# Two-stage transformer with mixed attention, convolutions and adaptive normalisation, weights streamed

A Trainium2 kernel in raw Bass, and a series of changes to it. Each change is traced through the code, then its result is given.

The kernel runs a plan of stages (`norm`, `in1`, `att1`, `out`, `up`, `down`, `final`, `mods`, `in2`, `att2`) on activations held in X, first for one block type and then for a second one modulated by MOD. Weight units stream through a ring of four slots; ACT and DVE split each unit into high and low parts, and PE forms each product with a weight unit from three matmuls. PE results go to alternating halves of PSUM, one half per token, and `S.evac` counts tokens that have been emptied, while `S.units_done` counts weight units consumed. The Pool computes the modulation sums into MOD from its own stream, counted by `S.mod_sums`. Work buffers share one arena at fixed offsets, so reuse of its bytes is ordered by the counting semaphores.

## The inputs

The reference program's inputs, by name, type and shape:

~~~text
x: float32 [1, 256, 1024]
norm_mix_g: float32 [2, 1024]
w_in: float32 [2, 1024, 2832]
conv_w: float32 [2, 31, 256]
conv_b: float32 [2, 256]
conv_ln_g: float32 [2, 256]
conv_ln_b: float32 [2, 256]
moba_out_g: float32 [2, 256]
gla_gate_w: float32 [2, 16, 256]
gla_gate_b: float32 [2, 256]
gla_out_g: float32 [2, 512]
w_out: float32 [2, 1024, 1024]
norm_ffn_g: float32 [2, 1024]
ffn_w_up: float32 [2, 1024, 5632]
ffn_conv_w: float32 [2, 3, 5632]
ffn_conv_b: float32 [2, 5632]
ffn_w_down: float32 [2, 2816, 1024]
final_g: float32 [1024]
c_2: float32 [1, 1024]
ctx_2: float32 [1, 256, 1024]
c_ctx_2: float32 [1024]
w_ada_2: float32 [2, 1024, 9216]
b_ada_2: float32 [2, 9216]
norm_g_2: float32 [2, 3, 1024]
w_ffn_up_2: float32 [2, 2, 1024, 5632]
w_ffn_down_2: float32 [2, 2, 2816, 1024]
w_in_2: float32 [2, 1024, 2304]
w_out_2: float32 [2, 1024, 1024]
qk_norm_g_2: float32 [2, 4, 64]
na_rpb_2: float32 [2, 8, 15, 31]
wa_sink_2: float32 [2, 8]
~~~

## The kernel

This version passes the check below. Parts that the changes do not touch are left out, as marked.

~~~python
from contextlib import ExitStack
import numpy as np
import concourse.bass as bass
from concourse import mybir
F32 = mybir.dt.float32
F32R = mybir.dt.float32r
I32 = mybir.dt.int32
ALU = mybir.AluOpType
ACT = mybir.ActivationFunctionType
AX = mybir.AxisListType
P = 128
D = 1024
KT = D // P
SEQ = 256
CTX = 256
DEPTH = 2
FF = 2816
FT = FF // P
PAIRS = FT // 2
TAPS = 31
HALO = TAPS - 1
CHUNK = 32
NCH = SEQ // CHUNK
RING = 4
AHEAD = 3
UNIT = 1024
ADA_RING = 2
N_MOD = 9
MODS = N_MOD * KT
ADA_UNITS = DEPTH * MODS
HALVINGS = 10
EPS = 1e-6
LN_EPS = 1e-5
BIG = -1e30
MIX_COLS = 2832
G_COL = 2304
_par = {}
_n = 0
def _col(name, n):
    global _n
    _par[name] = _n
    _n += n
# ... lines 43 to 60 left out
N_PAR = _n
# ... lines 62 to 65 left out
N_CONST = _n
class Stage:
    def __init__(self, kind, n_units, at, l=0, N=SEQ, blk=0, which=0, m0=0, pairs=0, ffn=0, gate=None, n=0,
                 last=False):
        self.kind, self.n_units = kind, n_units
        self.l, self.N, self.blk, self.which = l, N, blk, which
        self.m0, self.pairs, self.ffn, self.gate = m0, pairs, ffn, gate
        self.n, self.last = n, last
        self.u = at["u"]
        self.tok = at["tok"]
        self.h = at["h"]
        self.rs = at["rs"]
        self.sq = at["sq"]
        self.sa = at["sa"]
        self.nm = at["nm"]
        self.ia = at["ia"]
        self.hid = at["hid"]
        self.grp = at["grp"]
        self.sunk = at["sunk"]
class Group:
    def __init__(self, i, tok, nk, q, k, v, scale=1.0, mask=None, sink=None, sinks=None, si=0, out=None, yi=0,
                 dst=None):
        self.i, self.tok, self.nk, self.scale = i, tok, nk, scale
        self.q, self.k, self.v, self.mask = q, k, v, mask
        self.sink, self.sinks, self.si = sink, sinks, si
        self.out, self.yi, self.dst = out, yi, dst
class Counter:
    def __init__(self):
        self.steps = 0
        self.last = None
def make_plan():
    c = dict(u=0, tok=0, h=0, rs=0, sq=0, sa=0, nm=0, ia=0, hid=0, grp=0, sunk=0)
    stages = []
    def add(kind, units=0, more=(), **kw):
        stages.append(Stage(kind, units, c, **kw))
        c["u"] += units
        for name, n in dict(more).items():
            c[name] += n
    def ffn(l, N, blk, which=0, gate=None):
        groups = [PAIRS] if N == SEQ else [6, 5]
        m0 = 0
        for g in groups:
            add("up", units=4 * g, more=dict(tok=g, hid=g), l=l, N=N, blk=blk, m0=m0, pairs=g, ffn=which)
            add("down", units=2 * g, more=dict(tok=2), l=l, N=N, blk=blk, m0=m0, pairs=g, gate=gate, ffn=which)
            m0 += g
    def norm(l, N, blk, which):
        if blk == 2:
            add("mods", l=l, which=which)
        add("norm", more=dict(tok=1, h=8, rs=1, sq=1, sa=1, nm=1), l=l, N=N, blk=blk, which=which)
    for l in range(DEPTH):
        norm(l, SEQ, 1, 0)
        add("in1", units=23, more=dict(tok=6, ia=1), l=l)
        add("att1", more=dict(tok=11, h=8, rs=3, sq=3, grp=4), l=l)
        add("out", units=8, more=dict(tok=2), l=l, N=SEQ, blk=1)
        norm(l, SEQ, 1, 1)
        ffn(l, SEQ, 1)
    add("final", more=dict(tok=1, rs=1, sq=1, sa=1), l=0, N=SEQ, blk=1)
    for l in range(DEPTH):
        last = l == DEPTH - 1
        n2 = SEQ if last else SEQ + CTX
        norm(l, SEQ + CTX, 2, 0)
        ffn(l, SEQ + CTX, 2, 0, 0)
        norm(l, SEQ + CTX, 2, 1)
        add("in2", units=18, more=dict(tok=5, ia=4), l=l, last=last)
        n = 4 * 2 * 2 * (n2 // SEQ)
        add("att2", more=dict(tok=1 + 4 + 8 + n, rs=1, grp=n, sunk=n // 2), l=l, last=last)
        add("out", units=8, more=dict(tok=2), l=l, N=n2, blk=2, gate=1)
        norm(l, n2, 2, 2)
        ffn(l, n2, 2, 1, 2)
    return stages, c
PLAN, TOTAL = make_plan()
QB_ORDER = np.concatenate([np.arange(64) + 64 * h for t in range(4) for h in (t, t + 4)])
def bcast_last(ap, n):
    return ap.unsqueeze(2).to_broadcast([ap.shape[0], ap.shape[1], n])
def bcast_mid(ap, n):
    return ap.unsqueeze(1).to_broadcast([ap.shape[0], n, ap.shape[1]])
def flat(ap):
    return ap.rearrange("p a b -> p (a b)")
def qk_cols(st):
    q_tiles = (SEQ if st.last else SEQ + CTX) // P
    return [(t, tt) for t in range(8) for tt in range(q_tiles)] + [(t, tt) for t in range(8, 13) for tt in range(4)]
def up_loop(eng, st, split, post):
    for j in range(4):
        split(st.u + j)
    def macro(k, more):
        for j in range(4):
            split(st.u + 4 * (1 + k) + j, more)
            post(j, st.tok + k, k + more)
    turns = (st.pairs - 1) // 2
    if turns > 1:
        with eng.Fori(0, turns) as i:
            for k in range(2):
                macro(k, 2 * i)
    else:
        for k in range(2 * turns):
            macro(k, 0)
    for k in range(2 * turns, st.pairs - 1):
        macro(k, 0)
    for j in range(4):
        post(j, st.tok + st.pairs - 1, st.pairs - 1)
class Semaphores:
    def __init__(self, new):
# ... lines 168 to 172 left out
        self.w_lo = new("w_lo")
        self.units_done = new("units_done")
        self.mod_halves = new("mod_halves")
        self.mod_sums = new("mod_sums")
        self.evac = new("evac")
        self.gain_ready = new("gain_ready")
        self.squared_a = new("squared_a")
        self.squared = new("squared")
        self.stats = new("stats")
        self.var = new("var")
        self.log_var = new("log_var")
        self.rstd0 = new("rstd0")
        self.rstd = new("rstd")
# ... lines 186 to 234 left out
def build_kernel(nc, xT, ctxT, wstream, adastream, par, const, imask, cond, outT):
    with ExitStack() as ctx:
        def sb(name, shape, dt=F32):
            return ctx.enter_context(nc.sbuf_tensor(name, shape, dt))
        X = sb("X", [P, KT, 512])
# ... lines 240 to 245 left out
        PROD = sb("PROD", [P, 2, UNIT])
        PAR = sb("PAR", [P, N_PAR])
        CON = sb("CON", [P, N_CONST])
        MASKI = sb("MASKI", [P, P], I32)
        MOD = sb("MOD", [P, DEPTH, MODS, 2])
        GAIN = sb("GAIN", [P, 3, KT, 2])
        GATE = sb("GATE", [P, 3, KT, 2])
        SC = sb("SC", [P, 2, D])
        AT = sb("AT", [P, 8, P])
        V_ = sb("V_", [P, 112])
        L_ = sb("L_", [P, 112])
        R0 = sb("R0", [P, 112])
        T_ = sb("T_", [P, 112])
        RS = sb("RS", [P, 112])
        NM = sb("NM", [P, 2, 2])
        SM = sb("SM", [P, 2, 2])
        RI = sb("RI", [P, 2, 2])
        ES = sb("ES", [P, 2, 2])
        ARENA = 64 * 1024
        base = (nc.sbuf_base + 31) // 32 * 32
        arena = sb("arena", [P, ARENA // 4])
        def at(name, off, shape, dt=F32):
            size = 4 * int(np.prod(shape[1:]))
            assert off + size <= ARENA, (name, off, size)
            return nc.alloc_sbuf_tensor_at(name, shape, dt, offset=base + off)
        K = 1024
        HID_hi = at("HID_hi", 0, [P, 12 * 512], F32R)
        HID_lo = at("HID_lo", 24 * K, [P, 12 * 512], F32R)
        U = at("U", 48 * K, [P, 4, SEQ])
        SG = at("SG", 52 * K, [P, 2 * 512])
        HF = at("HF", 56 * K, [P, 2 * 512])
        SQ = at("SQ", 48 * K, [P, KT, 512])
        TMP = at("TMP", 16 * K, [P, KT, 512])
        Q = at("Q", 0, [P, 8, 512])
        KM = at("KM", 16 * K, [P, 5, 512])
        V = at("V", 26 * K, [P, 4, 640])
        PR = at("PR", 36 * K, [P, 2, 2, 512])
        PTS = at("PTS", 44 * K, [P, 2, 2, 512])
        SQ2 = at("SQ2", 36 * K, [P, 13, 512])
        BT = at("BT", 52 * K, [P, 48, 64])
        ROT = at("ROT", 36 * K, [P, 5, SEQ])
        QG = at("QG", 4 * K, [P, 2, SEQ])
        KG = at("KG", 6 * K, [P, 2, SEQ])
        KD = at("KD", 8 * K, [P, 2, SEQ])
        OM = at("OM", 10 * K, [P, 2, SEQ])
        AC = at("AC", 12 * K, [P, 2, SEQ])
        SGM = at("SGM", 14 * K, [P, 2, SEQ])
        HC = at("HC", 52 * K, [P, 2, HALO + SEQ])
        GG = at("GG", 55 * K, [P, SEQ])
        VG = at("VG", 56 * K, [P, 2, 512])
        SR = at("SR", 60 * K, [P, 4, SEQ])
        ST = at("ST", 36 * K, [P, NCH, 2, P])
        EG = at("EG", 30 * K, [P, 2, SEQ])
        EN = at("EN", 32 * K, [P, 2, SEQ])
        ED = at("ED", 34 * K, [P, 2, SEQ])
        Z = at("Z", 20 * K, [P, 2, SEQ])
        LA = at("LA", 14 * K, [P, 2, SEQ])
        GS = at("GS", 22 * K, [P, 2, SEQ])
        KDT = at("KDT", 44 * K, [P, 2, SEQ])
        OG = at("OG", 22 * K, [P, 4, SEQ])
        Y = at("Y", 0, [P, 8, SEQ])
        TMPA = at("TMPA", 52 * K, [P, 2, SEQ])
        SQA = at("SQA", 44 * K, [P, 8, SEQ])
        psum = [ctx.enter_context(nc.psum_tensor(f"half{i}", [P, 4, 512], F32)) for i in range(2)]
        def ps(tok):
            return psum[tok % 2]
        S = Semaphores(lambda name: ctx.enter_context(nc.semaphore(name)))
        raw_in, ada_in = S.raw_in, S.ada_in
        def con(name, n):
            o = _par["c_" + name]
            return CON[:, o:o + n]
        def par1(name, i=0, rows=slice(0, P)):
            o = _par[name] + i
            return PAR[rows, o:o + 1]
        ident = con("ident", 128)
        N_LOADS = 6
        def gain_of(st, kt, half):
            if st.blk == 1:
                return par1(("mix_g", "ffn_g")[st.which] + str(st.l), kt)
            return GAIN[:, st.which, kt, half:half + 1]
        def shift_of(st, kt, half):
            return MOD[:, st.l, 3 * st.which * KT + kt, half:half + 1]
        def wait(eng, sem, value):
            if isinstance(value, int) and value <= 0:
                return
            eng.wait_ge(sem, value)
# ... lines 332 to 369 left out
        def halves(N):
            return range(N // SEQ)
# ... lines 372 to 380 left out
            def load(slot, unit, lo_needed):
                wait(sp, S.w_lo, lo_needed)
                sp.dma_start(W_raw[:, slot, :], wstream[bass.ds(unit * P, P), :]).then_inc(raw_in[slot], 16)
# ... lines 384 to 395 left out
        def _(pool):
# ... lines 397 to 400 left out
            def column_tile(slot, l, t, i, row):
# ... lines 402 to 412 left out
                pool.tensor_tensor(sums[:, bass.ds(2 * MODS * l + 2 * t, 2)], PROD[:, :, 0], PROD[:, :, 1], ALU.add)\
                    .then_inc(S.mod_sums, 1)
                pool.wait_ge(S.mod_sums, n)
                if row is not None:
                    pool.dma_start(A_raw[:, slot, :], adastream[row, :]).then_inc(ada_in[slot], 16)
# ... lines 418 to 430 left out
        def _(pe):
            def three(out, wl, wh, xl, xh, start, stop):
                pe.matmul(out, wl, xh, start=start, stop=False, skip_group_check=True)
                pe.matmul(out, wh, xl, start=False, stop=False, skip_group_check=True)
                return pe.matmul(out, wh, xh, start=False, stop=stop, skip_group_check=True)
            def open_token(tok):
                wait(pe, S.evac, tok - 1)
            def feat_unit(ub, m, tok, q, N, h_wait):
                slot = (ub) % RING
                pe.wait_ge(S.w_lo, ub + 1 + 4 * m)
                for t in range(2):
                    for k in range(4):
                        kt = 4 * (q % 2) + k
                        if h_wait is not None:
                            wait(pe, S.h_ready, h_wait(kt))
                        c = slice(256 * k + 128 * t, 256 * k + 128 * t + 128)
                        mm = three(ps(tok)[:, 2 * (q // 2) + t, 0:N], W_lo[:, slot, c], W_hi[:, slot, c],
                                   H_lo[:, kt, 0:N], H_hi[:, kt, 0:N], kt == 0, kt == KT - 1)
                mm.then_inc(S.units_done, 1)
            def feat_macro(ub, m, tok, N, h_wait=None):
                open_token(tok)
                for q in range(4):
                    feat_unit(ub + q, m, tok, q, N, h_wait if q < 2 else None)
# ... lines 454 to 465 left out
            def three_t(out, kt, tk, slot, w, start=None, stop=None):
                start = (kt == 0) if start is None else start
                stop = (kt == KT - 1) if stop is None else stop
                pe.matmul(out, H_lo[:, kt, tk], W_hi[:, slot, w], start=start, stop=False, skip_group_check=True)
                pe.matmul(out, H_hi[:, kt, tk], W_lo[:, slot, w], start=False, stop=False, skip_group_check=True)
                product.last = pe.matmul(out, H_hi[:, kt, tk], W_hi[:, slot, w], start=False, stop=stop,
                                         skip_group_check=True)
            def last_of_unit():
                product.last.then_inc(S.units_done, 1)
            def stats(tok, cols, rhs, width):
                for c, blocks in enumerate(cols):
                    for i, b in enumerate(blocks):
                        mm = pe.matmul(ps(tok)[:, 0, width * c:width * c + width], b, rhs,
                                       start=(i == 0), stop=(i == len(blocks) - 1), skip_group_check=True)
                mm.then_inc(S.stats, 1)
            def spread(tok, st_rs, outs):
                pe.wait_ge(S.rstd, st_rs + 1)
                for out, src, rep in outs:
                    if rep == P:
                        mm = pe.transpose(out, src.to_broadcast([P, P]), ident)
                    for h in range(2 if rep == 64 else 0):
                        mm = pe.matmul(out[64 * h:64 * h + 64], src[:, h:h + 1].to_broadcast([P, 64]), ident,
                                       start=True, stop=True, skip_group_check=True)
                return mm
            def norm(st):
                tok = st.tok
                tts = st.N // P
                open_token(tok)
                pe.wait_ge(S.squared_a, st.sa + 1)
                for kt in range(KT):
                    if kt == KT // 2:
                        pe.wait_ge(S.squared, st.sq + 1)
                    for tt in range(tts):
                        mm = pe.matmul(ps(tok)[:, 0, tt:tt + 1], SQ[:, kt, P * tt:P * tt + P], con("ones", 1),
                                       start=(kt == 0 and tt == 0), stop=(kt == KT - 1), skip_group_check=True)
                mm.then_inc(S.stats, 1)
                mm = spread(tok, st.rs, [(ps(tok)[:, 1, P * tt:P * tt + P], RS[:, tt:tt + 1], P)
                                         for tt in range(tts)])
                mm.then_inc(S.rstd_b, 1)
            def in1(st):
                tok = st.tok
                hw = lambda kt: st.h - 8 + kt + 1
# ... lines 508 to 522 left out
            def scores(g):
                open_token(g.tok)
                for h in range(2):
                    b = slice(64 * h, 64 * h + 64)
                    mm = pe.matmul(ps(g.tok)[:, h, 0:g.nk], g.q[b], g.k[b], start=True, stop=True,
                                   skip_group_check=True)
                mm.then_inc(S.scores, 1)
            def probs_t(g):
                pe.wait_ge(S.probs, g.i + 1)
                for h in range(2):
                    for kb in range(g.nk // P):
                        mm = pe.transpose(ps(g.tok)[:, 2 + h, P * kb:P * kb + P],
                                          PR[:, g.i % 2, h, P * kb:P * kb + P], ident)
                mm.then_inc(S.probsT, 1)
            def weighted(g):
                pe.wait_ge(S.probsT_sb, g.i + 1)
                for h in range(2):
                    n = g.nk // P
                    for kb in range(n):
                        mm = pe.matmul(ps(g.tok)[64 * h:64 * h + 64, 0, 0:P], g.v(h, kb),
                                       PTS[:, g.i % 2, h, P * kb:P * kb + P], start=(kb == 0), stop=(kb == n - 1),
                                       skip_group_check=True)
                mm.then_inc(S.pv, 1)
            def groups(gs):
                scores(gs[0])
                for i, g in enumerate(gs):
                    probs_t(g)
                    if i + 1 < len(gs):
                        scores(gs[i + 1])
                    weighted(g)
            def att1(st):
# ... lines 554 to 615 left out
                mm.then_inc(S.mu, 1)
                pe.wait_ge(S.squared, st.sq + 1)
                stats(tok, [[SQA[:, t, P * tt:P * tt + P] for t in range(2)] for tt in range(2)],
                      con("ones", 1), 1)
# ... lines 620 to 640 left out
            def out_proj(st):
                wait(pe, S.h_ready, st.h)
                pe.wait_ge(S.evac, st.tok)
                for m in range(2):
                    feat_macro(st.u + 4 * m, 0, st.tok + m, st.N)
            def up(st):
                hw = lambda kt: st.h - 8 + kt + 1
                def macro(m_tok, ub, m, evac_base):
                    wait(pe, S.evac, evac_base)
                    for q in range(4):
                        feat_unit(ub + q, m, m_tok, q, st.N, None)
# ... lines 652 to 680 left out
            def in2(st):
                nq = SEQ if st.last else 512
                hw = lambda kt: st.h - 8 + kt + 1
                feat_macro(st.u, 0, st.tok, nq, hw)
                feat_macro(st.u + 4, 0, st.tok + 1, nq)
                feat_macro(st.u + 8, 0, st.tok + 2, 512)
                open_token(st.tok + 3)
                token_macro(st.u + 12, st.tok + 3, 512, 2)
                tok = st.tok + 4
                open_token(tok)
                for q in range(2):
                    u = st.u + 16 + q
                    pe.wait_ge(S.w_lo, u + 1)
                    for k in range(4):
                        kt = 4 * q + k
                        c = slice(256 * k, 256 * k + P)
                        three(ps(tok)[:, 0, :], W_lo[:, u % RING, c], W_hi[:, u % RING, c],
                              H_lo[:, kt, :], H_hi[:, kt, :], kt == 0, kt == KT - 1)
                    for tt in range(4):
                        for k in range(4):
                            kt = 4 * q + k
                            three_t(ps(tok)[:, 1, P * tt:P * tt + P], kt, slice(P * tt, P * tt + P), u % RING,
                                    slice(256 * k + P, 256 * k + 256), start=(kt == 0 and tt == 0))
                    last_of_unit()
            def att2(st):
                l, tok = st.l, st.tok
                nq = SEQ if st.last else 512
                open_token(tok)
                pe.wait_ge(S.in_act, st.ia)
                cols = qk_cols(st)
                stats(tok, [[SQ2[:, t, P * tt:P * tt + P]] for t, tt in cols], con("two", 2), 2)
                pe.wait_ge(S.rstd, st.rs + 1)
                for b, tiles in enumerate(((0, 4), (4, 8), (8, 12), (12, 13))):
                    tk = tok + 1 + b
# ... lines 715 to 743 left out
        def _(act):
            def split(ub, m=0):
                v = ub + AHEAD
                if v >= TOTAL["u"]:
                    return
                act.wait_ge(raw_in[v % RING], 16 * (v // RING + 1) + 16 * m)
                wait(act, S.units_done, ub + 4 * m)
                act.activation(W_hi[:, v % RING, :], W_raw[:, v % RING, :], ACT.Copy).then_inc(S.w_hi, 1)
            def done(n):
                act.wait_ge(S.units_done, n)
            def rstd0(rs, n):
                act.wait_ge(S.var, rs + 1)
                act.activation(L_[:, 0:n], V_[:, 0:n], ACT.Ln).then_inc(S.log_var, 1)
                act.wait_ge(S.log_var, rs + 1)
                act.activation(R0[:, 0:n], L_[:, 0:n], ACT.Exp, scale=-0.5).then_inc(S.rstd0, 1)
            def norm(st):
                N = st.N
                h = KT // 2
                after_final = st.blk == 2 and st.l == 0 and st.which == 0
                wait(act, S.evac, st.tok - (0 if after_final else 1))
                act.activation(SQ[:, 0:h, 0:N], X[:, 0:h, 0:N], ACT.Square).then_inc(S.squared_a, 1)
                wait(act, S.evac, st.tok)
                act.activation(SQ[:, h:KT, 0:N], X[:, h:KT, 0:N], ACT.Square).then_inc(S.squared, 1)
                rstd0(st.rs, N // P)
                if st.kind == "final":
                    return
                if st.blk == 2:
                    act.wait_ge(S.gain_ready, 3 * st.l + st.which + 1)
                for kt in range(KT):
                    act.wait_ge(S.scaled, 8 * st.nm + kt + 1)
                    if st.blk == 1:
                        act.activation(H_hi[:, kt, 0:N], TMP[:, kt, 0:N], ACT.Copy).then_inc(S.h_hi, 1)
                    else:
                        for hf in halves(N):
                            c = slice(SEQ * hf, SEQ * hf + SEQ)
                            a = act.activation(H_hi[:, kt, c], TMP[:, kt, c], ACT.Identity,
                                               bias=shift_of(st, kt, hf))
                        a.then_inc(S.h_hi, 1)
            def exps(g):
                act.wait_ge(S.negmax, g.i + 1)
                b = g.i % 2
                for h in range(2):
                    a = act.activation(PR[:, b, h, 0:g.nk], ps(g.tok)[:, h, 0:g.nk], ACT.Exp,
                                       bias=NM[:, b, h:h + 1], scale=g.scale, accum_out=SM[:, b, h:h + 1])
                a.then_inc(S.probs_exp, 1)
                if g.sink is not None:
                    for h in range(2):
                        a = act.activation(ES[:, b, h:h + 1], g.sink(h), ACT.Exp, bias=NM[:, b, h:h + 1])
                    a.then_inc(S.sink_exp, 1)
            def probs_t(g):
                act.wait_ge(S.probsT, g.i + 1)
                act.activation(PTS[:, g.i % 2, :, 0:g.nk], ps(g.tok)[:, 2:4, 0:g.nk], ACT.Copy)\
                   .then_inc(S.probsT_sb, 1)
            def y_part(g):
                if g.out is None:
                    return
                act.wait_ge(S.pv, g.i + 1)
                act.activation(H_hi[g.out], ps(g.tok)[:, 0, 0:P], ACT.Copy).then_inc(S.y_hi, 1)
            def groups(gs, extra=()):
                extra = list(extra)
# ... lines 804 to 813 left out
            def in1(st):
                l, tok, u = st.l, st.tok, st.u
                for j in range(st.n_units):
                    split(u + j)
                    if j == 4:
                        done(u + 4)
                        act.activation(SGM[:, :, :], ps(tok)[:, 2:4, 0:SEQ], ACT.Sigmoid).then_inc(S.sig, 1)
                done(u + 23)
                act.activation(SR[:, :, :], ps(tok + 5)[:, :, 0:SEQ], ACT.Silu).then_inc(S.in_act, 1)
            def att1(st):
                l = st.l
                act.wait_ge(S.gate_logits, l + 1)
                for t in range(2):
                    act.activation(Z[:, t, :], ps(st.tok)[:, 0, SEQ * t:SEQ * t + SEQ], ACT.Abs,
                                   bias=par1(f"gate_b{l}", t)).then_inc(S.gate_abs, 1)
                act.wait_ge(S.gate_abs, 2 * (l + 1))
                act.activation(EG[:, :, :], Z[:, :, :], ACT.Exp, scale=-1.0).then_inc(S.gate_e, 1)
                act.wait_ge(S.gate_e, l + 1)
                act.activation(EN[:, :, :], EG[:, :, :], ACT.Ln, bias=1.0).then_inc(S.gate_l, 1)
                def decay():
                    act.wait_ge(S.gate_d, l + 1)
                    act.activation(EG[:, :, :], GS[:, :, :], ACT.Exp, scale=1.0 / 16).then_inc(S.gate_exps, 1)
                    act.activation(EN[:, :, :], GS[:, :, :], ACT.Exp, scale=-1.0 / 16).then_inc(S.gate_exps, 1)
                    act.activation(ED[:, :, :], Z[:, :, :], ACT.Exp, scale=1.0 / 16).then_inc(S.gate_exps, 1)
                groups(groups1(st), [decay])
                act.wait_ge(S.centered, l + 1)
                act.activation(SQA[:, 0:2, :], AC[:, :, :], ACT.Square).then_inc(S.squared, 1)
                rstd0(st.rs, 2)
                act.wait_ge(S.evac, st.tok + 5)
                act.activation(SQA[:, 2:4, :], OM[:, :, :], ACT.Square).then_inc(S.squared, 1)
                rstd0(st.rs + 1, 8)
                act.wait_ge(S.evac, st.tok + 8)
                act.activation(SQA[:, 4:8, :], OG[:, :, :], ACT.Square).then_inc(S.squared, 1)
                rstd0(st.rs + 2, 8)
                act.wait_ge(S.ln_out, l + 1)
# ... lines 849 to 851 left out
                act.wait_ge(S.ln_act, l + 1)
                act.activation(H_hi[:, 0:2, 0:SEQ], Y[:, 0:2, :], ACT.Copy).then_inc(S.mix_hi, 1)
                act.wait_ge(S.mix_y, 2 * l + 1)
                act.activation(H_hi[:, 2:4, 0:SEQ], Y[:, 2:4, :], ACT.Copy).then_inc(S.mix_hi, 1)
                act.wait_ge(S.mix_y, 2 * l + 2)
                act.activation(H_hi[:, 4:8, 0:SEQ], Y[:, 4:8, :], ACT.Copy).then_inc(S.mix_hi, 1)
            def plain(st):
                for j in range(st.n_units):
                    split(st.u + j)
            def up(st):
                N = st.N
                if st.blk == 1:
                    def post(j, t, m):
# ... lines 865 to 876 left out
                        if j == 2:
                            act.wait_ge(S.hid_f32, st.hid + m + 1)
                            act.activation(HID_hi[:, bass.ds(512 * m, 512)], HF[:, 0:512], ACT.Copy)\
                               .then_inc(S.hid_hi, 1)
# ... lines 881 to 891 left out
            def in2(st):
                u, tok = st.u, st.tok
                nq = SEQ if st.last else 512
                ends = {4: (0, 4, nq), 8: (4, 8, nq), 12: (8, 12, 512)}
                def square(j):
                    a, b, n = ends[j]
                    done(u + j)
                    act.activation(SQ2[:, a:b, 0:n], ps(tok + j // 4 - 1)[:, :, 0:n], ACT.Square)\
                       .then_inc(S.in_act, 1)
                for j in range(st.n_units):
                    split(u + j)
                    if j in ends:
                        square(j)
                done(u + 18)
                act.activation(SQ2[:, 12, :], ps(tok + 4)[:, 0, :], ACT.Square).then_inc(S.in_act, 1)
            def att2(st):
                rstd0(st.rs, 2 * len(qk_cols(st)))
                groups(groups2(st))
# ... lines 910 to 919 left out
        def _(dve):
            count = Counter()
            def split(ub, m=0):
                v = ub + AHEAD
                if v >= TOTAL["u"]:
                    return
                dve.wait_ge(S.w_hi, v + 1 + 4 * m)
                dve.tensor_tensor(W_lo[:, v % RING, :], W_raw[:, v % RING, :], W_hi[:, v % RING, :].bitcast(F32),
                                  ALU.subtract).then_inc(S.w_lo, 1)
            def step(ins):
                count.steps += 1
                ins.then_inc(S.dve_step, 1)
                dve.wait_ge(S.dve_step, count.steps)
            def rstd(rs, src, n, size, eps):
                dve.wait_ge(S.stats, rs + 1)
                dve.tensor_scalar(V_[:, 0:n], src, 1.0 / size, eps, ALU.mult, ALU.add).then_inc(S.var, 1)
                dve.wait_ge(S.rstd0, rs + 1)
                step(dve.scalar_tensor_tensor(T_[:, 0:n], R0[:, 0:n], -0.5, R0[:, 0:n], ALU.mult, ALU.mult))
                step(dve.tensor_tensor(T_[:, 0:n], T_[:, 0:n], V_[:, 0:n], ALU.mult))
                dve.scalar_tensor_tensor(RS[:, 0:n], T_[:, 0:n], 1.5, R0[:, 0:n], ALU.add, ALU.mult)\
                   .then_inc(S.rstd, 1)
            def release(sem, value):
                dve.wait_ge(sem, value)
                dve.sem_inc(S.evac, 1)
            def norm(st):
                N, tok = st.N, st.tok
                if st.blk == 2:
                    dve.wait_ge(S.gain_ready, 3 * st.l + st.which + 1)
                rstd(st.rs, ps(tok)[:, 0, 0:N // P], N // P, D, EPS)
                dve.wait_ge(S.rstd_b, st.sq + 1)
                wait(dve, S.evac, st.tok)
                if st.kind == "final":
                    for kt in range(KT):
                        a = dve.scalar_tensor_tensor(X[:, kt, 0:N], X[:, kt, 0:N], par1("final_g", kt),
                                                     ps(tok)[:, 1, 0:N], ALU.mult, ALU.mult)
                    a.then_inc(S.evac, 1)
                    return
                def scale(kt):
                    for hf in halves(N):
                        c = slice(SEQ * hf, SEQ * hf + SEQ)
                        a = dve.scalar_tensor_tensor(TMP[:, kt, c], X[:, kt, c], gain_of(st, kt, hf),
                                                     ps(tok)[:, 1, c], ALU.mult, ALU.mult)
                    a.then_inc(S.scaled, 1)
                def low(kt):
                    dve.wait_ge(S.h_hi, 8 * st.nm + kt + 1)
                    for hf in halves(N):
                        c = slice(SEQ * hf, SEQ * hf + SEQ)
                        if st.blk == 1:
                            a = dve.tensor_tensor(H_lo[:, kt, c], TMP[:, kt, c], H_hi[:, kt, c].bitcast(F32),
                                                  ALU.subtract)
                        else:
                            a = dve.scalar_tensor_tensor(H_lo[:, kt, c], TMP[:, kt, c], shift_of(st, kt, hf),
                                                         H_hi[:, kt, c].bitcast(F32), ALU.add, ALU.subtract)
                    a.then_inc(S.h_ready, 1)
                for kt in range(KT):
                    scale(kt)
                    if kt:
                        low(kt - 1)
                release(S.scaled, 8 * st.nm + 8)
                low(KT - 1)
            def done(n):
                dve.wait_ge(S.units_done, n)
            def maxima(g):
                dve.wait_ge(S.scores, g.i + 1)
                b = g.i % 2
                sc = ps(g.tok)[:, 0:2, 0:g.nk]
                if g.mask is not None:
                    w = g.mask.shape[2]
                    step(dve.tensor_tensor(ps(g.tok)[:, 0:2, 0:w], ps(g.tok)[:, 0:2, 0:w], g.mask, ALU.add))
                if g.sink is None and g.scale == 1.0:
                    dve.tensor_reduce(NM[:, b, :], sc, AX.X, ALU.max, negate=True).then_inc(S.negmax, 1)
                else:
                    step(dve.tensor_reduce(NM[:, b, :], sc, AX.X, ALU.max, negate=True))
                    if g.sink is None:
                        dve.tensor_scalar(NM[:, b, :], NM[:, b, :], g.scale, None, ALU.mult).then_inc(S.negmax, 1)
                    else:
                        step(dve.tensor_scalar(ES[:, b, :], g.sinks, -1.0, None, ALU.mult))
                        dve.tensor_tensor(NM[:, b, :], NM[:, b, :], ES[:, b, :], ALU.min).then_inc(S.negmax, 1)
            def normalise(g):
                dve.wait_ge(S.probs_exp, g.i + 1)
                b = g.i % 2
                if g.sink is not None:
                    dve.wait_ge(S.sink_exp, g.si + 1)
                    step(dve.tensor_tensor(SM[:, b, :], SM[:, b, :], ES[:, b, :], ALU.add))
                step(dve.reciprocal(RI[:, b, :], SM[:, b, :]))
                for h in range(2):
                    a = dve.tensor_scalar(PR[:, b, h, 0:g.nk], PR[:, b, h, 0:g.nk], RI[:, b, h:h + 1], None, ALU.mult)
                a.then_inc(S.probs, 1)
            def result(g):
                if g.out is None:
                    dve.wait_ge(S.pv, g.i + 1)
                    dve.tensor_copy(g.dst, ps(g.tok)[:, 0, 0:P]).then_inc(S.evac, 1)
                else:
                    dve.wait_ge(S.y_hi, g.yi + 1)
                    dve.tensor_tensor(H_lo[g.out], ps(g.tok)[:, 0, 0:P], H_hi[g.out].bitcast(F32), ALU.subtract)\
                       .then_inc(S.evac, 1)
# ... lines 1016 to 1078 left out
            def att1(st):
# ... lines 1080 to 1083 left out
                for t in range(2):
                    b = par1(f"gate_b{l}", t)
                    dve.tensor_scalar(LA[:, t, :], lg[:, t, :], b, 0.0, ALU.add, ALU.min).then_inc(S.gate_min, 1)
                release(S.gate_min, 2 * (l + 1))
                def cumulate():
# ... lines 1089 to 1097 left out
                def decay():
                    dve.wait_ge(S.gate_exps, 3 * (l + 1))
                    dve.tensor_tensor(KD[:, :, :], KG[:, :, :], ED[:, :, :], ALU.mult)
                    dve.scalar_tensor_tensor(flat(QG[:, :, :]), flat(QG[:, :, :]), 0.125, flat(EG[:, :, :]), ALU.mult,
                                             ALU.mult)
                    dve.tensor_tensor(KG[:, :, :], KG[:, :, :], EN[:, :, :], ALU.mult).then_inc(S.gla_in, 1)
# ... lines 1104 to 1182 left out
            def out_proj(st):
                for j in range(8):
                    split(st.u + j)
                    if j == 4:
                        update(st, st.tok, 0, st.u + 4)
                update(st, st.tok + 1, 1, st.u + 8)
            def down(st):
                n = st.pairs
                for j in range(2 * n):
                    split(st.u + j)
                    if j == n:
                        update(st, st.tok, 0, st.u + n)
                update(st, st.tok + 1, 1, st.u + 2 * n)
            def up(st):
                N = st.N
                if st.blk == 1:
                    def post(j, t, m):
                        if j == 0:
                            o = _par[f"ffn_conv{st.l}"]
                            for k in (1, 2):
                                for b in range(4):
                                    if k == 1:
                                        dve.wait_ge(S.biased, 4 * (st.hid) + 4 * m + b + 1)
                                    else:
                                        dve.wait_ge(S.conv1, 4 * (st.hid) + 4 * m + b + 1)
                                    c = o + 4 * b + 16 * m + 2 - k
                                    a = dve.scalar_tensor_tensor(U[:, b, k:SEQ], ps(t)[:, b, 0:SEQ - k],
# ... lines 1210 to 1213 left out
                        if j == 2:
                            dve.wait_ge(S.silued, st.hid + m + 1)
                            dve.tensor_tensor(HF[:, 0:512], SG[:, 0:512], U[:, 2:4, :].rearrange("p a b -> p (a b)"),
                                              ALU.mult).then_inc(S.hid_f32, 1)
                        if j == 3:
                            dve.wait_ge(S.hid_hi, st.hid + m + 1)
                            c = bass.ds(512 * m, 512)
                            dve.tensor_tensor(HID_lo[:, c], HF[:, 0:512], HID_hi.bitcast(F32)[:, c], ALU.subtract)\
                               .then_inc(S.hid_ready, 1)
                else:
                    def post(j, t, m):
                        if j == 1:
                            dve.wait_ge(S.silued, st.hid + m + 1)
                            wait(dve, S.hid_ready, st.hid + m)
                            dve.tensor_tensor(HF[:, 0:2 * N].rearrange("p (a b) -> p a b", a=2),
                                              SG[:, 0:2 * N].rearrange("p (a b) -> p a b", a=2),
                                              ps(t)[:, 2:4, 0:N], ALU.mult).then_inc(S.evac, 1)
                        if j == 3:
                            dve.wait_ge(S.hid_hi, st.hid + m + 1)
                            c = bass.ds(2 * N * m, 2 * N)
                            dve.tensor_tensor(HID_lo[:, c], HF[:, 0:2 * N], HID_hi.bitcast(F32)[:, c], ALU.subtract)\
                               .then_inc(S.hid_ready, 1)
                up_loop(dve, st, split, post)
            def mods(st):
                l, w = st.l, st.which
                a = 3 * KT * w
                dve.wait_ge(S.mod_sums, MODS * l + a + 3 * KT)
                o = _par[f"b_ada{l}"] + a
                m = MOD[:, l, a:a + 3 * KT, :]
                step(dve.tensor_tensor(m, m, bcast_last(PAR[:, o:o + 3 * KT], 2), ALU.add))
                o = _par[f"norm_g{l}"] + KT * w
                step(dve.tensor_scalar(GAIN[:, w, :, :], m[:, KT:2 * KT, :], 1.0, None, ALU.add))
                dve.tensor_tensor(GAIN[:, w, :, :], GAIN[:, w, :, :], bcast_last(PAR[:, o:o + KT], 2), ALU.mult)
                dve.tensor_scalar(GATE[:, w, :, :], m[:, 2 * KT:, :], 1.0 if w == 1 else 0.5, None, ALU.mult)\
                    .then_inc(S.gain_ready, 1)
            def in2(st):
                u, tok = st.u, st.tok
                nq = SEQ if st.last else 512
                for j in range(st.n_units + 1):
                    if j < st.n_units:
                        split(u + j)
                    if j in (4, 8, 12):
                        dve.wait_ge(S.in_act, st.ia + j // 4)
                        m = j // 4 - 1
                        dst = (Q[:, 0:4, 0:nq], Q[:, 4:8, 0:nq], KM[:, 0:4, :])[m]
                        dve.tensor_copy(dst, ps(tok + m)[:, :, 0:(nq if m < 2 else 512)]).then_inc(S.evac, 1)
                    if j == 16:
                        done(u + 16)
                        dve.tensor_copy(V[:, :, 0:512], ps(tok + 3)[:, :, :]).then_inc(S.evac, 1)
                    if j == 18:
                        dve.wait_ge(S.in_act, st.ia + 4)
                        dve.tensor_copy(KM[:, 4, :], ps(tok + 4)[:, 0, :])
                        dve.tensor_copy(V[:, :, 512:640], ps(tok + 4)[:, 1, :].rearrange("p (t n) -> p t n", t=4))\
                           .then_inc(S.evac, 1)
# ... lines 1268 to 1312 left out
def _constants():
    C_ = np.zeros((P, N_CONST), np.float32)
    def put(name, a):
        o = _par["c_" + name]
        a = a.reshape(a.shape[0], -1)
        C_[:a.shape[0], o:o + a.shape[1]] = a
# ... lines 1319 to 1331 left out
    put("reset", np.tile(k[None] % CHUNK != 0, (P, 1)))
# ... lines 1333 to 1344 left out
def _columns(v):
    return v.reshape(-1, P).T
def _parameters(a):
    out = np.zeros((P, N_PAR), np.float32)
    def put(name, v):
        o = _par[name]
        out[:v.shape[0], o:o + v.shape[1]] = v
# ... lines 1352 to 1375 left out
    def unit(block):
        n = block.shape[0] // P
        out[at[0]].reshape(P, n, UNIT // n)[:] = block.reshape(n, P, UNIT // n).transpose(1, 0, 2)
        at[0] += 1
    def columns(w):
        for c in range(0, w.shape[1], 256):
            for kh in range(2):
                unit(w[512 * kh:512 * kh + 512, c:c + 256])
# ... lines 1384 to 1412 left out
def kernel(**inputs):
# ... lines 1414 to 1431 left out
    args = [nc.dram_tensor(n, v.shape, _mybir.dt.from_np(v.dtype), kind="ExternalInput").ap()
            for n, v in arrays.items()]
    args.append(nc.dram_tensor("outT", (P, KT, SEQ), F32, kind="ExternalOutput").ap())
# ... lines 1435 to 1439 left out
~~~

## The check

Each version is built for the chip and then run in the instruction-level simulator with its race detector on. The run must end, and the outputs must be finite and agree with the reference within bounds. A version can fail by a data race (a PSUM bank conflict among them), a semaphore race, a deadlock, NaN or inf, wrong values, a read of memory that it has not written, or a refusal by the build. The simulator fills memory that was never written with NaN and refuses most reads of bytes that still belong to an earlier tile.

## Change 1, to the kernel above

~~~diff
--- before.py
+++ after.py
@@ -76,7 +76,6 @@
         self.h = at["h"]
         self.rs = at["rs"]
         self.sq = at["sq"]
-        self.sa = at["sa"]
         self.nm = at["nm"]
         self.ia = at["ia"]
         self.hid = at["hid"]
@@ -94,7 +93,7 @@
         self.steps = 0
         self.last = None
 def make_plan():
-    c = dict(u=0, tok=0, h=0, rs=0, sq=0, sa=0, nm=0, ia=0, hid=0, grp=0, sunk=0)
+    c = dict(u=0, tok=0, h=0, rs=0, sq=0, nm=0, ia=0, hid=0, grp=0, sunk=0)
     stages = []
     def add(kind, units=0, more=(), **kw):
         stages.append(Stage(kind, units, c, **kw))
@@ -111,7 +110,7 @@
     def norm(l, N, blk, which):
         if blk == 2:
             add("mods", l=l, which=which)
-        add("norm", more=dict(tok=1, h=8, rs=1, sq=1, sa=1, nm=1), l=l, N=N, blk=blk, which=which)
+        add("norm", more=dict(tok=1, h=8, rs=1, sq=1, nm=1), l=l, N=N, blk=blk, which=which)
     for l in range(DEPTH):
         norm(l, SEQ, 1, 0)
         add("in1", units=23, more=dict(tok=6, ia=1), l=l)
@@ -119,7 +118,7 @@
         add("out", units=8, more=dict(tok=2), l=l, N=SEQ, blk=1)
         norm(l, SEQ, 1, 1)
         ffn(l, SEQ, 1)
-    add("final", more=dict(tok=1, rs=1, sq=1, sa=1), l=0, N=SEQ, blk=1)
+    add("final", more=dict(tok=1, rs=1, sq=1), l=0, N=SEQ, blk=1)
     for l in range(DEPTH):
         last = l == DEPTH - 1
         n2 = SEQ if last else SEQ + CTX
@@ -176,7 +175,6 @@
         self.mod_sums = new("mod_sums")
         self.evac = new("evac")
         self.gain_ready = new("gain_ready")
-        self.squared_a = new("squared_a")
         self.squared = new("squared")
         self.stats = new("stats")
         self.var = new("var")
@@ -274,7 +272,7 @@
         U = at("U", 48 * K, [P, 4, SEQ])
         SG = at("SG", 52 * K, [P, 2 * 512])
         HF = at("HF", 56 * K, [P, 2 * 512])
-        SQ = at("SQ", 48 * K, [P, KT, 512])
+        SQ = at("SQ", 0, [P, KT, 512])
         TMP = at("TMP", 16 * K, [P, KT, 512])
         Q = at("Q", 0, [P, 8, 512])
         KM = at("KM", 16 * K, [P, 5, 512])
@@ -491,14 +489,9 @@
                 tok = st.tok
                 tts = st.N // P
                 open_token(tok)
-                pe.wait_ge(S.squared_a, st.sa + 1)
-                for kt in range(KT):
-                    if kt == KT // 2:
-                        pe.wait_ge(S.squared, st.sq + 1)
-                    for tt in range(tts):
-                        mm = pe.matmul(ps(tok)[:, 0, tt:tt + 1], SQ[:, kt, P * tt:P * tt + P], con("ones", 1),
-                                       start=(kt == 0 and tt == 0), stop=(kt == KT - 1), skip_group_check=True)
-                mm.then_inc(S.stats, 1)
+                pe.wait_ge(S.squared, st.sq + 1)
+                stats(tok, [[SQ[:, kt, P * tt:P * tt + P] for kt in range(KT)] for tt in range(tts)],
+                      con("ones", 1), 1)
                 mm = spread(tok, st.rs, [(ps(tok)[:, 1, P * tt:P * tt + P], RS[:, tt:tt + 1], P)
                                          for tt in range(tts)])
                 mm.then_inc(S.rstd_b, 1)
@@ -758,12 +751,8 @@
                 act.activation(R0[:, 0:n], L_[:, 0:n], ACT.Exp, scale=-0.5).then_inc(S.rstd0, 1)
             def norm(st):
                 N = st.N
-                h = KT // 2
-                after_final = st.blk == 2 and st.l == 0 and st.which == 0
-                wait(act, S.evac, st.tok - (0 if after_final else 1))
-                act.activation(SQ[:, 0:h, 0:N], X[:, 0:h, 0:N], ACT.Square).then_inc(S.squared_a, 1)
                 wait(act, S.evac, st.tok)
-                act.activation(SQ[:, h:KT, 0:N], X[:, h:KT, 0:N], ACT.Square).then_inc(S.squared, 1)
+                act.activation(SQ[:, :, 0:N], X[:, :, 0:N], ACT.Square).then_inc(S.squared, 1)
                 rstd0(st.rs, N // P)
                 if st.kind == "final":
                     return
@@ -954,13 +943,14 @@
                                                      ps(tok)[:, 1, 0:N], ALU.mult, ALU.mult)
                     a.then_inc(S.evac, 1)
                     return
-                def scale(kt):
+                for kt in range(KT):
                     for hf in halves(N):
                         c = slice(SEQ * hf, SEQ * hf + SEQ)
                         a = dve.scalar_tensor_tensor(TMP[:, kt, c], X[:, kt, c], gain_of(st, kt, hf),
                                                      ps(tok)[:, 1, c], ALU.mult, ALU.mult)
                     a.then_inc(S.scaled, 1)
-                def low(kt):
+                release(S.scaled, 8 * st.nm + 8)
+                for kt in range(KT):
                     dve.wait_ge(S.h_hi, 8 * st.nm + kt + 1)
                     for hf in halves(N):
                         c = slice(SEQ * hf, SEQ * hf + SEQ)
@@ -971,12 +961,6 @@
                             a = dve.scalar_tensor_tensor(H_lo[:, kt, c], TMP[:, kt, c], shift_of(st, kt, hf),
                                                          H_hi[:, kt, c].bitcast(F32), ALU.add, ALU.subtract)
                     a.then_inc(S.h_ready, 1)
-                for kt in range(KT):
-                    scale(kt)
-                    if kt:
-                        low(kt - 1)
-                release(S.scaled, 8 * st.nm + 8)
-                low(KT - 1)
             def done(n):
                 dve.wait_ge(S.units_done, n)
             def maxima(g):
~~~

The change squares X into SQ in one activation under S.squared, moves SQ to arena offset 0, sums it through stats, and runs every TMP scaling before the H_lo pass. Two things are to be checked: whether all accesses to the buffers now under SQ are ordered against its writes and reads, and whether each column's start flag in ps(tok) bank 0 leaves the other columns' sums intact.

SQ takes 8·512·4 bytes, 16 KiB, so at offset 0 it ends where TMP begins at `16 * K`. It covers Q, Y, the small buffers from QG to SGM, LA on SGM's bytes, and the front of HID_hi. ACT writes it after `wait(act, S.evac, st.tok)`, one increment for each earlier token; `out_proj` and `down` close with `update` calls given their last unit, `st.u + 8` and `st.u + 2 * n`. PE's reads end in the matmul that raises `S.stats`, and the Trainium skill's TensorE page says matmuls complete in program order. DVE waits on `S.stats` in `rstd`, and ACT passes `S.var`, raised after that, so both move on only when SQ has been read.

`stats` sets `start=(i == 0)` once per column, up to four columns in bank 0. The PSUM page says this clears the bank's written bits and keeps its data. Columns are the outer loop, so all eight matmuls of a column precede the next start, and a finished sum receives no further addition. The scalings wait for no `S.h_hi`, so all eight run before the H_lo pass.

Verdict: it passes the check.

Result: the version passed the check.

## Change 2, on top of change 1

~~~diff
--- before.py
+++ after.py
@@ -108,8 +108,6 @@
             add("down", units=2 * g, more=dict(tok=2), l=l, N=N, blk=blk, m0=m0, pairs=g, gate=gate, ffn=which)
             m0 += g
     def norm(l, N, blk, which):
-        if blk == 2:
-            add("mods", l=l, which=which)
         add("norm", more=dict(tok=1, h=8, rs=1, sq=1, nm=1), l=l, N=N, blk=blk, which=which)
     for l in range(DEPTH):
         norm(l, SEQ, 1, 0)
@@ -122,6 +120,7 @@
     for l in range(DEPTH):
         last = l == DEPTH - 1
         n2 = SEQ if last else SEQ + CTX
+        add("mods", l=l)
         norm(l, SEQ + CTX, 2, 0)
         ffn(l, SEQ + CTX, 2, 0, 0)
         norm(l, SEQ + CTX, 2, 1)
@@ -259,7 +258,7 @@
         SM = sb("SM", [P, 2, 2])
         RI = sb("RI", [P, 2, 2])
         ES = sb("ES", [P, 2, 2])
-        ARENA = 64 * 1024
+        ARENA = 66 * 1024
         base = (nc.sbuf_base + 31) // 32 * 32
         arena = sb("arena", [P, ARENA // 4])
         def at(name, off, shape, dt=F32):
@@ -757,7 +756,7 @@
                 if st.kind == "final":
                     return
                 if st.blk == 2:
-                    act.wait_ge(S.gain_ready, 3 * st.l + st.which + 1)
+                    act.wait_ge(S.gain_ready, st.l + 1)
                 for kt in range(KT):
                     act.wait_ge(S.scaled, 8 * st.nm + kt + 1)
                     if st.blk == 1:
@@ -933,7 +932,7 @@
             def norm(st):
                 N, tok = st.N, st.tok
                 if st.blk == 2:
-                    dve.wait_ge(S.gain_ready, 3 * st.l + st.which + 1)
+                    dve.wait_ge(S.gain_ready, st.l + 1)
                 rstd(st.rs, ps(tok)[:, 0, 0:N // P], N // P, D, EPS)
                 dve.wait_ge(S.rstd_b, st.sq + 1)
                 wait(dve, S.evac, st.tok)
@@ -1219,17 +1218,19 @@
                                .then_inc(S.hid_ready, 1)
                 up_loop(dve, st, split, post)
             def mods(st):
-                l, w = st.l, st.which
-                a = 3 * KT * w
-                dve.wait_ge(S.mod_sums, MODS * l + a + 3 * KT)
-                o = _par[f"b_ada{l}"] + a
-                m = MOD[:, l, a:a + 3 * KT, :]
-                step(dve.tensor_tensor(m, m, bcast_last(PAR[:, o:o + 3 * KT], 2), ALU.add))
-                o = _par[f"norm_g{l}"] + KT * w
-                step(dve.tensor_scalar(GAIN[:, w, :, :], m[:, KT:2 * KT, :], 1.0, None, ALU.add))
-                dve.tensor_tensor(GAIN[:, w, :, :], GAIN[:, w, :, :], bcast_last(PAR[:, o:o + KT], 2), ALU.mult)
-                dve.tensor_scalar(GATE[:, w, :, :], m[:, 2 * KT:, :], 1.0 if w == 1 else 0.5, None, ALU.mult)\
-                    .then_inc(S.gain_ready, 1)
+                l = st.l
+                dve.wait_ge(S.mod_sums, MODS * (l + 1))
+                o = _par[f"b_ada{l}"]
+                step(dve.tensor_tensor(MOD[:, l, :, :], MOD[:, l, :, :], bcast_last(PAR[:, o:o + MODS], 2), ALU.add))
+                m9 = MOD[:, l, :, :].rearrange("p (j k) b -> p j k b", j=N_MOD)
+                for w in range(3):
+                    o = _par[f"norm_g{l}"] + 8 * w
+                    g = bcast_last(PAR[:, o:o + 8], 2)
+                    step(dve.tensor_scalar(GAIN[:, w, :, :], m9[:, 3 * w + 1, :, :], 1.0, None, ALU.add))
+                    dve.tensor_tensor(GAIN[:, w, :, :], GAIN[:, w, :, :], g, ALU.mult)
+                    a = dve.tensor_scalar(GATE[:, w, :, :], m9[:, 3 * w + 2, :, :], 1.0 if w == 1 else 0.5, None,
+                                          ALU.mult)
+                a.then_inc(S.gain_ready, 1)
             def in2(st):
                 u, tok = st.u, st.tok
                 nq = SEQ if st.last else 512
~~~

The change computes a layer's GAIN, GATE and biased MOD in one mods stage instead of three, counts S.gain_ready once per layer, and enlarges ARENA to 66 KiB. Two things are to be checked: whether S.mod_sums can reach MODS * (l + 1) before any stage that depends on mods, and whether the last GATE write's S.gain_ready increment covers every GAIN and MOD value that norm reads.

Each Pool column tile ends in a `pool.tensor_tensor` into `sums` with `.then_inc(S.mod_sums, 1)`, at column `2 * MODS * l + 2 * t`. MODS is 72, so the two waits ask for 72 and 144, and 144 is ADA_UNITS. The version it starts from asks for `MODS * l + a + 3 * KT`, which at w = 2 is also 72 and 144, two norms later. After a tile the Pool waits on its own `S.mod_sums` and refills its own `A_raw` slot, steps that take nothing from a norm. The layer's 72 sums can therefore arrive while DVE stands in `mods`.

The biased MOD and each GAIN sum go through `step`, so DVE waits for them before the next read. The GAIN product is followed by a GATE operation, and the one at w = 2 raises `S.gain_ready`. The skill's VectorE page counts an intervening DVE operation or a semaphore as enough against a stale read; both stand before DVE's norm. One increment per layer matches `st.l + 1`, and ACT reads MOD behind the same wait.

Verdict: it passes the check.

Result: the version passed the check.

## Change 3, to the kernel above

~~~diff
--- before.py
+++ after.py
@@ -261,6 +261,7 @@
         SM = sb("SM", [P, 2, 2])
         RI = sb("RI", [P, 2, 2])
         ES = sb("ES", [P, 2, 2])
+        NS = sb("NS", [P, 2, 2])
         ARENA = 64 * 1024
         base = (nc.sbuf_base + 31) // 32 * 32
         arena = sb("arena", [P, ARENA // 4])
@@ -528,15 +529,15 @@
                                    skip_group_check=True)
                 mm.then_inc(S.scores, 1)
             def probs_t(g):
-                pe.wait_ge(S.probs, g.i + 1)
                 for h in range(2):
+                    pe.wait_ge(S.probs, 2 * g.i + h + 1)
                     for kb in range(g.nk // P):
                         mm = pe.transpose(ps(g.tok)[:, 2 + h, P * kb:P * kb + P],
                                           PR[:, g.i % 2, h, P * kb:P * kb + P], ident)
-                mm.then_inc(S.probsT, 1)
+                    mm.then_inc(S.probsT, 1)
             def weighted(g):
-                pe.wait_ge(S.probsT_sb, g.i + 1)
                 for h in range(2):
+                    pe.wait_ge(S.probsT_sb, 2 * g.i + h + 1)
                     n = g.nk // P
                     for kb in range(n):
                         mm = pe.matmul(ps(g.tok)[64 * h:64 * h + 64, 0, 0:P], g.v(h, kb),
@@ -780,20 +781,20 @@
                                                bias=shift_of(st, kt, hf))
                         a.then_inc(S.h_hi, 1)
             def exps(g):
-                act.wait_ge(S.negmax, g.i + 1)
                 b = g.i % 2
                 for h in range(2):
-                    a = act.activation(PR[:, b, h, 0:g.nk], ps(g.tok)[:, h, 0:g.nk], ACT.Exp,
-                                       bias=NM[:, b, h:h + 1], scale=g.scale, accum_out=SM[:, b, h:h + 1])
-                a.then_inc(S.probs_exp, 1)
-                if g.sink is not None:
-                    for h in range(2):
-                        a = act.activation(ES[:, b, h:h + 1], g.sink(h), ACT.Exp, bias=NM[:, b, h:h + 1])
-                    a.then_inc(S.sink_exp, 1)
+                    act.wait_ge(S.negmax, 2 * g.i + h + 1)
+                    act.activation(PR[:, b, h, 0:g.nk], ps(g.tok)[:, h, 0:g.nk], ACT.Exp,
+                                   bias=NM[:, b, h:h + 1], scale=g.scale, accum_out=SM[:, b, h:h + 1])\
+                       .then_inc(S.probs_exp, 1)
+                    if g.sink is not None:
+                        act.activation(ES[:, b, h:h + 1], g.sink(h), ACT.Exp, bias=NM[:, b, h:h + 1])\
+                           .then_inc(S.sink_exp, 1)
             def probs_t(g):
-                act.wait_ge(S.probsT, g.i + 1)
-                act.activation(PTS[:, g.i % 2, :, 0:g.nk], ps(g.tok)[:, 2:4, 0:g.nk], ACT.Copy)\
-                   .then_inc(S.probsT_sb, 1)
+                for h in range(2):
+                    act.wait_ge(S.probsT, 2 * g.i + h + 1)
+                    act.activation(PTS[:, g.i % 2, h, 0:g.nk], ps(g.tok)[:, 2 + h, 0:g.nk], ACT.Copy)\
+                       .then_inc(S.probsT_sb, 1)
             def y_part(g):
                 if g.out is None:
                     return
@@ -986,25 +987,29 @@
                 if g.mask is not None:
                     w = g.mask.shape[2]
                     step(dve.tensor_tensor(ps(g.tok)[:, 0:2, 0:w], ps(g.tok)[:, 0:2, 0:w], g.mask, ALU.add))
-                if g.sink is None and g.scale == 1.0:
-                    dve.tensor_reduce(NM[:, b, :], sc, AX.X, ALU.max, negate=True).then_inc(S.negmax, 1)
-                else:
-                    step(dve.tensor_reduce(NM[:, b, :], sc, AX.X, ALU.max, negate=True))
-                    if g.sink is None:
-                        dve.tensor_scalar(NM[:, b, :], NM[:, b, :], g.scale, None, ALU.mult).then_inc(S.negmax, 1)
-                    else:
-                        step(dve.tensor_scalar(ES[:, b, :], g.sinks, -1.0, None, ALU.mult))
-                        dve.tensor_tensor(NM[:, b, :], NM[:, b, :], ES[:, b, :], ALU.min).then_inc(S.negmax, 1)
+                if g.sink is not None:
+                    dve.tensor_scalar(NS[:, b, :], g.sinks, -1.0, None, ALU.mult)
+                for h in range(2):
+                    top = NM[:, b, h:h + 1]
+                    a = dve.tensor_reduce(top, sc[:, h, :], AX.X, ALU.max, negate=True)
+                    if g.sink is not None:
+                        step(a)
+                        a = dve.tensor_tensor(top, top, NS[:, b, h:h + 1], ALU.min)
+                    if g.scale != 1.0:
+                        step(a)
+                        a = dve.tensor_scalar(top, top, g.scale, None, ALU.mult)
+                    a.then_inc(S.negmax, 1)
             def normalise(g):
-                dve.wait_ge(S.probs_exp, g.i + 1)
                 b = g.i % 2
-                if g.sink is not None:
-                    dve.wait_ge(S.sink_exp, g.si + 1)
-                    step(dve.tensor_tensor(SM[:, b, :], SM[:, b, :], ES[:, b, :], ALU.add))
-                step(dve.reciprocal(RI[:, b, :], SM[:, b, :]))
                 for h in range(2):
-                    a = dve.tensor_scalar(PR[:, b, h, 0:g.nk], PR[:, b, h, 0:g.nk], RI[:, b, h:h + 1], None, ALU.mult)
-                a.then_inc(S.probs, 1)
+                    dve.wait_ge(S.probs_exp, 2 * g.i + h + 1)
+                    total = SM[:, b, h:h + 1]
+                    if g.sink is not None:
+                        dve.wait_ge(S.sink_exp, 2 * g.si + h + 1)
+                        step(dve.tensor_tensor(total, total, ES[:, b, h:h + 1], ALU.add))
+                    step(dve.reciprocal(RI[:, b, h:h + 1], total))
+                    dve.tensor_scalar(PR[:, b, h, 0:g.nk], PR[:, b, h, 0:g.nk], RI[:, b, h:h + 1], None, ALU.mult)\
+                       .then_inc(S.probs, 1)
             def result(g):
                 if g.out is None:
                     dve.wait_ge(S.pv, g.i + 1)
~~~

The change splits the softmax handoffs between engines by head, doubling their semaphore counts, and keeps the negated sinks in a new buffer NS. Two things are to be checked: whether every wait on S.negmax, S.probs_exp, S.sink_exp, S.probs, S.probsT and S.probsT_sb matches two increments per group, and whether the NS write, issued without step, has completed before the ALU.min that reads it.

`maxima` ends each head with `a.then_inc(S.negmax, 1)`. `exps` raises `S.probs_exp` and, with a sink, `S.sink_exp` per head; `normalise` does so for `S.probs`, PE's `probs_t` for `S.probsT`, ACT's for `S.probsT_sb`. That is two increments per group on each. The waits are `2 * g.i + h + 1`, and `2 * g.si + h + 1` for sinks: 1 and 2 for group 0, 3 and 4 for group 1. The overlap this opens keeps to separate banks, as the skill's PSUM page requires: ACT reads scores in bank 0 while DVE reduces bank 1, and copies bank 2 while PE fills bank 3. `weighted` writes bank 0 behind `S.probsT_sb`, which follows head 0's exponential.

DVE writes NS, then issues the `tensor_reduce` of head 0, then `step(a)` waits for that reduction, then `ALU.min` reads NS. The VectorE page says an intervening DVE operation or a semaphore removes the stale read, and both are here. ES is now written by ACT and read by DVE behind `S.sink_exp`.

Verdict: it passes the check.

Result: the version passed the check.
